# A change to a kernel

A Trainium2 kernel in raw Bass. Each change is traced through the code before it is run; then its result is given, and at the end why.

## The inputs

From the reference program:

~~~python
D_MODEL = 1024
BATCH = 1
SEQ = 1024
DEPTH = 2
N_EVEN = (DEPTH + 1) // 2
N_ODD = DEPTH // 2
MLA_HEADS = 8
MLA_NOPE = 64
MLA_ROPE = 32
MLA_V = 64
MLA_Q_RANK = 256
MLA_KV_RANK = 128
MLA_COLS = MLA_Q_RANK + MLA_KV_RANK + MLA_ROPE
MLA_SCALE = (MLA_NOPE + MLA_ROPE) ** -0.5
Q_BLOCK = 128
GDN_HEADS = 8
GDN_DK = 64
GDN_DV = 64
GDN_CONV = 4
GDN_CHUNK = 64
GDN_QKV = GDN_HEADS * (2 * GDN_DK + GDN_DV)
GDN_COLS = GDN_QKV + 2 * GDN_HEADS + GDN_HEADS * GDN_DV
HY_IN = MLA_COLS + GDN_COLS
HY_MIX = MLA_HEADS * MLA_V + GDN_HEADS * GDN_DV
RET_HEADS = 8
RET_DK = D_MODEL // RET_HEADS
RET_DV = 2 * D_MODEL // RET_HEADS
RET_CHUNK = 128
RET_IN = RET_HEADS * (2 * RET_DK + 2 * RET_DV)
RET_MIX = RET_HEADS * RET_DV
N_GROUPS = 4
EXPERTS_PER_GROUP = 8
N_EXPERTS = N_GROUPS * EXPERTS_PER_GROUP
TOP_K_IN_GROUP = 2
EXPERT_FF = 512
MOE_BLOCK = 128
ROPE_BASE = 10000.0
LN_EPS = 1e-5
RMS_EPS = 1e-6
DEEPNORM_ALPHA = (2.0 * DEPTH) ** 0.25
N_MOD = 6
~~~

The reference program's inputs, by name, type and shape:

~~~text
x: float32 [1, 1024, 1024]
c: float32 [1, 1024]
positions: int32 [1, 1024]
ada_w: float32 [2, 1024, 6144]
ada_b: float32 [2, 6144]
ln_mix_g: float32 [2, 1024]
ln_mix_b: float32 [2, 1024]
ln_ffn_g: float32 [2, 1024]
ln_ffn_b: float32 [2, 1024]
hy_w_in: float32 [1, 1024, 2480]
mla_q_norm: float32 [1, 256]
mla_w_uq: float32 [1, 256, 768]
mla_kv_norm: float32 [1, 128]
mla_w_ukv: float32 [1, 128, 1024]
gdn_conv_w: float32 [1, 4, 1536]
gdn_a_log: float32 [1, 8]
gdn_dt_bias: float32 [1, 8]
gdn_norm: float32 [1, 64]
hy_w_out: float32 [1, 1024, 1024]
ret_w_in: float32 [1, 1024, 6144]
ret_gn_g: float32 [1, 2048]
ret_gn_b: float32 [1, 2048]
ret_w_out: float32 [1, 2048, 1024]
moe_w_group: float32 [2, 1024, 4]
moe_b_group: float32 [2, 4]
moe_w_expert: float32 [2, 1024, 32]
moe_b_expert: float32 [2, 32]
moe_w_gate: float32 [2, 32, 1024, 512]
moe_w_up: float32 [2, 32, 1024, 512]
moe_w_down: float32 [2, 32, 512, 1024]
~~~

## The kernel

This version passes the check below. Parts that the changes do not touch are left out, as marked.

~~~python
import math
from contextlib import ExitStack
import numpy as np
import concourse.bass as bass
from concourse import mybir
from concourse.alu_op_type import AluOpType as ALU
P = 128
D = 1024
T = 1024
NT = T // P
KD = D // P
DEPTH = 2
# ... lines 13 to 27 left out
RDK, RDV = 128, 256
RET_MIX = HEADS * RDV
NG, EPG = 4, 8
NE = NG * EPG
# ... lines 32 to 37 stand in the diff
DVE_COLS = DVE_BANKS * 512
F32 = mybir.dt.float32
I32 = mybir.dt.int32
U32 = mybir.dt.uint32
ACT = mybir.ActivationFunctionType
AX = mybir.AxisListType
class Chain:
    def __init__(self, eng, sem, base=0):
        self.eng, self.sem, self.base, self.n = eng, sem, base, 0
    def mark(self, ins):
        ins.then_inc(self.sem, 1)
        self.n += 1
    def do(self, ins):
        self.mark(ins)
        self.eng.wait_ge(self.sem, self.base + self.n)
class Program:
    def __init__(self, nc, io):
        self.nc, self.io = nc, io
        self.keep = ExitStack()
    def sb(self, ctx, name, shape, dt=F32):
        return ctx.enter_context(self.nc.sbuf_tensor(name, shape, dt))
    def ps(self, ctx, name, shape, dt=F32):
        return ctx.enter_context(self.nc.psum_tensor(name, shape, dt))
    def sems(self, ctx, tag, *names):
        got = [self.nc.alloc_semaphore(f"{tag}_{n}") for n in names]
        def release():
            self.nc.clear_and_free_semaphores(got)
            self.nc.all_engine_barrier()
        ctx.callback(release)
        return got
def constants(g):
    nc, io = g.nc, g.io
    k = g.keep
    g.ident = g.sb(k, "ident", [P, P])
    g.ones = g.sb(k, "ones", [P, P])
    g.upto = g.sb(k, "upto", [P, P])
    g.before = g.sb(k, "before", [P, P])
# ... lines 75 to 82 left out
    with ExitStack() as ctx:
# ... lines 84 to 89 left out
        turn = g.sb(ctx, "turn", [P, NT, NFREQ])
# ... lines 91 to 102 left out
        w_in = g.sems(ctx, "c", *[f"w_in{i}" for i in range(4)])
# ... lines 104 to 245 left out
        x_in = g.sems(ctx, tag, *[f"x_in{i}" for i in range(4)])
        block = ctx.enter_context(nc.Block())
        shift, scale = g.mod[:, layer, 3 * which, :], g.mod[:, layer, 3 * which + 1, :]
# ... lines 249 to 267 left out
        def take(eng, half, out):
            for t in range(NT):
                n = 2 * t + half
                eng.wait_ge(turned, n + 1)
                for j in range(4):
                    kk = 4 * half + j
                    dst, src = g.hT[:, kk, t * P:(t + 1) * P], pt[n % 4][:, j * P:(j + 1) * P]
                    if half == 0:
                        ins = eng.activation(dst, src, ACT.Identity, bias=shift[:, kk:kk + 1],
                                             scale=scale[:, kk:kk + 1])
                    else:
                        ins = eng.tensor_scalar(dst, src, scale[:, kk:kk + 1], shift[:, kk:kk + 1],
                                                ALU.mult, ALU.add)
                ins.then_inc(out, 1)
# ... lines 282 to 287 left out
def bc(ap, shape):
    return ap.to_broadcast(list(shape))
def gdn_convolve(g, qkvT):
    nc, io = g.nc, g.io
# ... lines 292 to 299 left out
        w_in = g.sems(ctx, "gc", "w_in0", "w_in1")
# ... lines 301 to 348 left out
    nc, io = g.nc, g.io
# ... lines 350 to 500 left out
def attention(g, o):
    nc, io = g.nc, g.io
# ... lines 503 to 507 left out
    with ExitStack() as ctx:
# ... lines 509 to 511 left out
        qT = [g.sb(ctx, f"at_qT{u}", [QD, T]) for u in range(2)]
        kT = [g.sb(ctx, f"at_kT{u}", [QD, T]) for u in range(2)]
# ... lines 514 to 519 stand in the diff
        sc = [g.ps(ctx, f"at_s{u}", [P, T]) for u in range(2)]
        pt = [g.ps(ctx, f"at_pt{u}", [P, 512]) for u in range(2)]
        po = [g.ps(ctx, f"at_po{u}", [P, 512]) for u in range(2)]
        (w_in, krok, staged, kd, qd, kok, qok, scored, maxed, probs, turned, pTok, pv, topd, invd, normed, oTd, oTok) = g.sems(
# ... lines 524 to 526 left out
        PAIR = HEADS // 2
        @block.sync
# ... lines 529 to 536 stand in the diff
                    pool.wait_ge(kd, m * 2)
                    pool.wait_ge(qd, m * 2)
# ... lines 539 to 545 left out
        def _(pe):
            def scores(m, n):
# ... lines 548 to 550 left out
                end = (i + 1) * P
# ... lines 552 to 645 left out
    nc, io = g.nc, g.io
# ... lines 647 to 651 left out
        sb = lambda name, shape, dt=F32: g.sb(ctx, "dr_" + name, shape, dt)
# ... lines 653 to 693 left out
        S = dict(zip(names, g.sems(ctx, "dr", *names)))
# ... lines 695 to 1057 left out
                dve.tensor_tensor(osb[:, :, :], osb[:, :, :], col(ors[:, :], H, GD), ALU.mult).then_inc(S["yd"], 1)
                wait("yd", n * 2 + 1)
                gate = w4(o.gate[:, bass.ds(n, 1), :].rearrange("p a w -> p (a w)"))
                dve.tensor_tensor(osb[:, :, :], osb[:, :, :], gate, ALU.mult).then_inc(S["yd"], 1)
# ... lines 1062 to 1129 left out
    def __init__(self, g, ctx):
        self.mixT = g.sb(ctx, "mixT0", [P, KD, T])
        self.ab = g.sb(ctx, "gdn_ab", [P, NT, 2 * HEADS])
        self.gate = g.sb(ctx, "gdn_gate", [P, NT, HEADS * GD])
# ... lines 1134 to 1138 left out
class ResidualNorm:
    NZ, NX = 5, 4
    def __init__(self, g, ctx, tag, x_dram, out_dram, layer, gate, gain, bias):
        self.g, self.x_dram, self.out_dram = g, x_dram, out_dram
        self.gain_row, self.bias_row = gain, bias
        self.gate = g.mod[:, layer, gate, :]
        sb = lambda name, shape: g.sb(ctx, f"{tag}_{name}", shape)
        self.gate_b = sb("gate_b", [P, D])
        self.gain_b = sb("gain_b", [P, D])
        self.bias_b = sb("bias_b", [P, D])
        self.diag = sb("diag", [P, KD, P])
        self.x = [sb(f"x{i}", [P, D]) for i in range(self.NX)]
        self.z = [sb(f"z{i}", [P, D]) for i in range(self.NZ)]
        self.stats = sb("stats", [P, NT, 2, 6])
        self.mv = sb("mv", [P, NT, 2])
        self.rstd = sb("rstd", [P, NT])
        self.nmr = sb("nmr", [P, NT])
        names = "rows diagd gated gatec zmul zsum stat moments rooted rstdd nmrd normed gained done stored".split()
        self.S = dict(zip(names, g.sems(ctx, tag, *names)))
        self.x_in = g.sems(ctx, tag, *[f"x_in{i}" for i in range(self.NX)])
# ... lines 1159 to 1166 left out
    def store(self, sp, t):
        sp.wait_ge(self.S["done"], t + 1)
        sp.dma_start(self.out_dram[t * P:(t + 1) * P, :], self.z[t % self.NZ][:, :]).then_inc(self.S["stored"], 16)
# ... lines 1170 to 1179 left out
        for kk in range(KD):
# ... lines 1181 to 1184 left out
        for half in range(2):
# ... lines 1186 to 1201 left out
        S, z = self.S, self.z[t % self.NZ]
# ... lines 1203 to 1212 left out
        for half in range(2):
# ... lines 1214 to 1219 left out
        S, r = self.S, self.rstd[:, t:t + 1]
# ... lines 1221 to 1226 left out
        S, z = self.S, self.z[t % self.NZ]
# ... lines 1228 to 1232 left out
        S = self.S
# ... lines 1234 to 1243 left out
        S, z = self.S, self.z[t % self.NZ]
# ... lines 1245 to 1247 left out
        pool.tensor_tensor(z[:, :], z[:, :], self.bias_b[:, :], ALU.add).then_inc(S["done"], 1)
def mix_out(g, tag, mixT, nk, w, x_dram, out_dram, layer):
    nc, io = g.nc, g.io
# ... lines 1251 to 1253 left out
        py = [g.ps(ctx, f"{tag}_py{i}", [P, D]) for i in range(3)]
        proj, = g.sems(ctx, tag, "proj")
        w_in = g.sems(ctx, tag, *[f"w_in{i}" for i in range(nk // 4)])
# ... lines 1257 to 1290 left out
def retention(g, mixT):
    nc, io = g.nc, g.io
# ... lines 1293 to 1297 left out
    with ExitStack() as ctx:
        sb = lambda name, shape, dt=F32: g.sb(ctx, f"ret_{name}", shape, dt)
# ... lines 1300 to 1329 left out
        S = dict(zip(names, g.sems(ctx, "ret", *names)))
        w_in = g.sems(ctx, "ret", "w_in0", "w_in1")
# ... lines 1332 to 1334 left out
        at = off = 0
# ... lines 1336 to 1340 left out
        pairs = HEADS // 2
        before = lambda m, s: m * STEPS + max(s, 0)
        after = lambda m, s: m * STEPS + s + 1
# ... lines 1344 to 1396 left out
                def turn(s):
                    pe.wait_ge(S["roped"], m * 6 * STEPS + 6 * s + 6)
                    pe.wait_ge(S["turnc"], before(m, s))
                    for i in range(2):
                        mm = pe.transpose(p_turn[:, i * P:(i + 1) * P], qkr[s % 4][:, i, :], g.ident[:, :])
                    mm.then_inc(S["turned"], 1)
# ... lines 1403 to 1447 left out
                def take(s):
                    u, b = s // NT, s % 4
                    act.wait_ge(S["qkv"], after(m, s))
                    act.wait_ge(S["roped"], m * 6 * STEPS + max(6 * (s - 1), 0))
                    act.wait_ge(S["out"], before(m, s - 3))
                    act.copy(v[b][:, :], p_qkv[s % 2][:, QK:512])
                    for i in range(2):
                        ins = act.activation(qk[s % 2][:, i, :], p_qkv[s % 2][:, i * RDK:(i + 1) * RDK], ACT.Copy,
                                             scale=dp[:, i, bass.ds(m, 1), u])
                    ins.then_inc(S["taken"], 1)
# ... lines 1458 to 1489 left out
        def _(dve):
# ... lines 1491 to 1498 left out
            with dve.Fori(0, pairs) as m:
# ... lines 1500 to 1519 left out
                def finish(s):
                    u, t, st = s // NT, s % NT, state[s % 2]
# ... lines 1522 to 1531 left out
                def centre(s):
                    dve.wait_ge(S["roots"], after(m, s))
                    dve.wait_ge(S["back"], before(m, s - 3))
                    dve.tensor_scalar(z[s % 4][:, :], p_out[:, 0:RDV], mv[s % 2][:, 0:1], rstd[s % 2][:, 0:1],
                                      ALU.subtract, ALU.mult).then_inc(S["norms"], 1)
# ... lines 1537 to 1544 left out
                        mask(s - 1)
class Routing:
# ... lines 1547 to 1559 stand in the diff
        sb = lambda name, shape, dt=F32: g.sb(ctx, f"{tag}_{name}", shape, dt)
        w = sb("w", [P, KD, NR])
# ... lines 1562 to 1565 left out
        iota = sb("iota", [P, P])
        tok = sb("tok", [P, NT])
        gm, gs, gi, m1, m2, i1, i2, ex, tw = (sb(n, [P, NT]) for n in "gm gs gi m1 m2 i1 i2 ex tw".split())
        t4, g1h = sb("t4", [P, NT, NG]), sb("g1h", [P, NT, NG])
        t32 = sb("t32", [P, NT, NG, EPG])
        es, t8 = sb("es", [P, NT, EPG]), sb("t8", [P, NT, EPG])
# ... lines 1572 to 1578 stand in the diff
        lo_i, hi_i = sb("lo_i", [P, NT, 2], I32), sb("hi_i", [P, NT, 2], I32)
# ... lines 1580 to 1594 stand in the diff
        def _(sp):
            sp.dma_start(bias[:, 0:NG], io["moe_b_group"][layer].partition_broadcast(P)).then_inc(S["b_in"], 16)
            sp.dma_start(bias[:, NG:NR], io["moe_b_expert"][layer].partition_broadcast(P)).then_inc(S["b_in"], 16)
            with nc.allow_non_contiguous_dma(reason="the group logits' weights, 16 bytes a row"):
                sp.dma_start(w[:, :, 0:NG], io["moe_w_group"][layer].rearrange("(k p) n -> p k n", p=P))\
# ... lines 1600 to 1615 stand in the diff
            for t in range(NT):
# ... lines 1617 to 1619 left out
            mm.then_inc(S["logits"], 1)
            pe.wait_ge(S["onehot"], 1)
            pe.matmul(pr[:, 0:NT * NE], g.before[:, :], C[:, :, :], start=True, stop=False)
            pe.matmul(pr[:, 0:NT * NE], g.ones[:, :], Cp[:, 0:NT, :], start=False, stop=True)
            pe.matmul(pr[:, NT * NE:(NT + 1) * NE], g.ones[:, :], Cp[:, NT, :], start=True, stop=True)\
                .then_inc(S["ranked"], 1)
            for n in range(2 * NT):
                pe.wait_ge(S["hit"], 2 * n + 2)
                pe.matmul(pk[:, 0:NBLK], A[n % 2][:, :], B[n % 2][:, :], start=(n == 0), stop=(n == 2 * NT - 1))\
                    .then_inc(S["placed"], 1)
# ... lines 1630 to 1636 left out
        def _(dve):
            ch = Chain(dve, S["steps"])
            tt = lambda out, a, b, op: ch.do(dve.tensor_tensor(out, a, b, op))
            ts = lambda out, a, s1, s2, op0, op1=None: ch.do(
                dve.tensor_scalar(out, a, s1, s2, op0, op1) if op1 is not None else dve.tensor_scalar(out, a, s1, s2, op0))
            red = lambda out, a, op: ch.do(dve.tensor_reduce(out, a, AX.X, op))
# ... lines 1643 to 1661 left out
            dve.tensor_tensor(t4[:, :, :], G, c3(gm[:, :], NG), ALU.subtract).then_inc(S["grp"], 1)
# ... lines 1663 to 1673 left out
            dve.tensor_tensor(ex[:, :], m2[:, :], m1[:, :], ALU.subtract).then_inc(S["diff"], 1)
            dve.wait_ge(S["gexp"], 1)
            red(gs[:, :], t4[:, :, :], ALU.add)
            ch.do(dve.reciprocal(gs[:, :], gs[:, :]))
            dve.wait_ge(S["dexp"], 1)
            ts(tw[:, :], ex[:, :], 1.0, None, ALU.add)
            ch.do(dve.reciprocal(tw[:, :], tw[:, :]))
            tt(r.weight[:, :, 0], gs[:, :], tw[:, :], ALU.mult)
            tt(r.weight[:, :, 1], r.weight[:, :, 0], ex[:, :], ALU.mult)
# ... lines 1683 to 1688 stand in the diff
                tt(Cp[:, t + 1, :], Cp[:, t, :], C[:, t, :], ALU.add)
            dve.sem_inc(S["onehot"], 1)
# ... lines 1691 to 1707 stand in the diff
            ch.do(dve.tensor_copy(lo[:, :, :], lo_i[:, :, :]))
            ch.do(dve.tensor_copy(hi[:, :, :], hi_i[:, :, :]))
            for n in range(2 * NT):
                t, k = n // 2, n % 2
                if n >= 2:
                    dve.wait_ge(S["placed"], n - 1)
                dve.tensor_scalar(A[n % 2][:, :], iota[:, :], lo[:, t, k:k + 1], tok[:, t:t + 1], ALU.is_equal,
# ... lines 1715 to 1743 stand in the diff
        hs = [sb(f"hs{s}", [P, FH]) for s in range(2)]
        hid = [sb(f"hid{s}", [P, FH]) for s in range(2)]
        hidT = sb("hidT", [P, 2, KF // 2, 2, HALF])
        y = [sb(f"y{u}", [P, 2, DH]) for u in range(2)]
        px = [g.ps(ctx, f"{tag}_px{i}", [P, 512]) for i in range(2)]
# ... lines 1749 to 1918 stand in the diff
    with ExitStack() as ctx:
        rn = ResidualNorm(g, ctx, tag, x_dram, out_dram, layer, 5, io["ln_ffn_g"][layer], io["ln_ffn_b"][layer])
        rows = [[g.sb(ctx, f"{tag}_r{k}_{b}", [P, D]) for b in range(NR)] for k in range(2)]
        weights = g.sb(ctx, f"{tag}_weights", [P, NT, 2, P])
        py = [g.ps(ctx, f"{tag}_py{i}", [P, D]) for i in range(3)]
        weighed, summed = g.sems(ctx, tag, "weighed", "summed")
        r_in = g.sems(ctx, tag, *[f"r_in{b}" for b in range(NR)])
# ... lines 1926 to 1930 left out
        def _(pool):
            def gather(t):
                if t >= NR:
                    pool.wait_ge(summed, t - NR + 1)
                for k in range(2):
                    pool.indirect_dma_start(out=rows[k][t % NR][:, :], out_offset=None, in_=y_dram,
                                            in_offset=bass.IndirectOffsetOnAxis(ap=r.slot[:, t, k:k + 1], axis=0))\
                        .then_inc(r_in[t % NR], 16)
# ... lines 1939 to 1968 left out
        def _(act):
# ... lines 1970 to 1985 stand in the diff
def layer_1(g, x2, out):
    nc, io = g.nc, g.io
    x3 = nc.dram_tensor("x3", [T, D], F32).ap()
    with ExitStack() as mixer:
        mixT = g.sb(mixer, "mixT1", [P, RET_MIX // P, T])
        with ExitStack() as hctx:
            modulated(g, hctx, "mix1")
            modulate(g, "m1", x2, 1, 0)
            retention(g, mixT)
        mix_out(g, "mo1", mixT, RET_MIX // P, io["ret_w_out"][0], x2, x3, 1)
    moe(g, "f1", x3, out.rearrange("b s d -> (b s) d"), 1)
# ... lines 1997 to 2002 stand in the diff
            hctx = ExitStack()
            modulated(g, hctx, "mix0")
            modulate(g, "m0", x, 0, 0)
# ... lines 2006 to 2024 left out
def kernel(**inputs):
# ... lines 2026 to 2030 left out
    arrays, io = {}, {}
    for name in _INS:
        a = _np.ascontiguousarray(inputs[name])
        arrays[f"in_{name}_dram"] = a
        io[name] = nc.dram_tensor(f"in_{name}_dram", a.shape, _mybir.dt.from_np(a.dtype), kind="ExternalInput").ap()
# ... lines 2036 to 2039 left out
~~~

## The check

Each version is built for the chip and then run in the instruction-level simulator with its race detector on. The run must end, and the outputs must be finite and agree with the reference within bounds. A version can fail by a data race, a semaphore race, a deadlock, NaN or inf, wrong values, a read of memory that it has not written, or a refusal by the build. The simulator fills memory that was never written with NaN and refuses most reads of bytes that still belong to an earlier tile.

## Change 1, to the kernel above

~~~diff
--- before.py
+++ after.py
@@ -32,6 +32,7 @@
 FF = 512
 PAIRS = 2 * T
 NBLK = PAIRS // P + NE
+QUAD = 4
 NFREQ = RDK // 2
 PE_BANKS = 5
 DVE_BANKS = NMOD * D // 512 - PE_BANKS
@@ -514,6 +515,9 @@
         p = [g.sb(ctx, f"at_p{u}", [P, T]) for u in range(2)]
         pT = [g.sb(ctx, f"at_pT{u}", [P, NB, P]) for u in range(2)]
         otok = g.sb(ctx, "at_o", [P, NT, 2 * VD])
+        blank = g.sb(ctx, "at_blank", [P, D])
+        blanked, cleared = g.sems(ctx, "at", "blanked", "cleared")
+        spare = range(NE, NBLK)
         nmax = g.sb(ctx, "at_nmax", [P, NI])
         tot = g.sb(ctx, "at_tot", [P, NI])
         inv = g.sb(ctx, "at_inv", [P, NI])
@@ -529,8 +533,13 @@
         def _(sp):
             sp.dma_start(wk_all[:, :, :], io["mla_w_ukv"][0].rearrange("p (h n) -> p h n", h=HEADS)[:, :, 0:NOPE])\
                 .then_inc(w_in, 16)
+            sp.wait_ge(blanked, 1)
+            for i in spare:
+                sp.dma_start(g.y_dram[i * P:(i + 1) * P, :], blank[:, :]).then_inc(cleared, 16)
+            sp.wait_ge(cleared, 16 * len(spare))
         @block.gpsimd
         def _(pool):
+            pool.memset(blank[:, :], 0.0).then_inc(blanked, 1)
             pool.wait_ge(w_in, 16)
             with pool.Fori(0, PAIR) as m:
                 for u in range(2):
@@ -1547,13 +1556,12 @@
     def __init__(self, g, ctx, tag):
         self.weight = g.sb(ctx, f"{tag}_weight", [P, NT, 2])
         self.slot = g.sb(ctx, f"{tag}_slot", [P, NT, 2], I32)
-        self.token = g.sb(ctx, f"{tag}_token", [P, NBLK + 2], I32)
+        self.token = g.sb(ctx, f"{tag}_token", [P, NBLK + QUAD], I32)
         self.full = g.sb(ctx, f"{tag}_full", [1, NBLK], I32)
         self.expert = g.sb(ctx, f"{tag}_expert", [1, NBLK], I32)
-        self.used = g.sb(ctx, f"{tag}_used", [1, 1], I32)
-def route(g, tag, r, layer, y_dram=None):
+        self.used = g.sb(ctx, f"{tag}_used", [1, 2], I32)
+def route(g, tag, r, layer, ew):
     nc, io = g.nc, g.io
-    spare = range(PAIRS // P, NBLK) if y_dram is not None else ()
     NR = NG + NE
     BIG = 99.0
     with ExitStack() as ctx:
@@ -1572,7 +1580,8 @@
         O = [sb(f"O{i}", [P, NT, NE]) for i in range(2)]
         C = sb("C", [P, NT, NE])
         Cp = sb("Cp", [P, NT + 1, NE])
-        cnt, nb, cum, zero = (sb(n, [P, NE]) for n in "cnt nb cum zero".split())
+        cnt, nb, cum, zero, more = (sb(n, [P, NE]) for n in "cnt nb cum zero more".split())
+        rsel, far, eid = (sb(n, [P, NT, 2]) for n in "rsel far eid".split())
         rank = sb("rank", [P, NT, NE])
         st = sb("st", [P, NT, NE])
         slotf = sb("slotf", [P, NT, 2])
@@ -1580,15 +1589,15 @@
         lo, hi = sb("lo", [P, NT, 2]), sb("hi", [P, NT, 2])
         A = [sb(f"A{i}", [P, P]) for i in range(2)]
         B = [sb(f"B{i}", [P, NBLK]) for i in range(2)]
-        be = sb("be", [1, NBLK, NE])
+        NX = NBLK - NE
+        be = sb("be", [1, NX, NE])
         bes = sb("bes", [1, NBLK])
-        tokf = sb("tokf", [P, NBLK + 2])
+        tokf = sb("tokf", [P, NBLK + QUAD])
         usf = sb("usf", [1, 2])
         pl = g.ps(ctx, f"{tag}_pl", [P, 512])
         pr = g.ps(ctx, f"{tag}_pr", [P, 512])
         pk = g.ps(ctx, f"{tag}_pk", [P, 512])
-        blank = sb("blank", [P, D])
-        names = "w_in b_in blanked cleared iotas logits steps grp gexp diff dexp onehot ranked hit placed".split()
+        names = "w_in b_in iotas logits steps grp gexp diff dexp onehot ranked hit placed".split()
         S = dict(zip(names, g.sems(ctx, tag, *names)))
         block = ctx.enter_context(nc.Block())
         @block.sync
@@ -1600,16 +1609,11 @@
                     .then_inc(S["w_in"], 16)
                 sp.dma_start(w[:, :, NG:NR], io["moe_w_expert"][layer].rearrange("(k p) n -> p k n", p=P))\
                     .then_inc(S["w_in"], 16)
-            sp.wait_ge(S["blanked"], 1)
-            for i in spare:
-                sp.dma_start(y_dram[i * P:(i + 1) * P, :], blank[:, :]).then_inc(S["cleared"], 16)
-            if len(spare):
-                sp.wait_ge(S["cleared"], 16 * len(spare))
+            ew.first_loads(sp)
         @block.gpsimd
         def _(pool):
             pool.iota(iota_i[:, :], [[1, P]], base=0, channel_multiplier=0).then_inc(S["iotas"], 1)
             pool.iota(tok_i[:, :], [[P, NT]], base=1, channel_multiplier=1).then_inc(S["iotas"], 1)
-            pool.memset(blank[:, :], 0.0).then_inc(S["blanked"], 1)
         @block.tensor
         def _(pe):
             pe.wait_ge(S["w_in"], 32)
@@ -1683,6 +1687,7 @@
             for k, idx in enumerate((i1, i2)):
                 ch.do(dve.scalar_tensor_tensor(out=idx[:, :], in0=gi[:, :], scalar=float(EPG), in1=idx[:, :],
                                                op0=ALU.mult, op1=ALU.add))
+                ch.do(dve.tensor_copy(eid[:, :, k], idx[:, :]))
                 tt(O[k][:, :, :], bc(iota[:, 0:NE].unsqueeze(1), [P, NT, NE]), c3(idx[:, :], NE), ALU.is_equal)
             tt(C[:, :, :], O[0][:, :, :], O[1][:, :, :], ALU.add)
             for t in range(NT):
@@ -1691,17 +1696,24 @@
             dve.wait_ge(S["ranked"], 1)
             ch.do(dve.tensor_copy(rank[:, :, :].rearrange("p t e -> p (t e)"), pr[:, 0:NT * NE]))
             ch.do(dve.tensor_copy(cnt[:, :], pr[:, NT * NE:(NT + 1) * NE]))
-            ts(nb[:, :], cnt[:, :], 0.5, None, ALU.is_gt)
-            for m in range(1, T // P):
+            ts(nb[:, :], cnt[:, :], P + 0.5, None, ALU.is_gt)
+            for m in range(2, T // P):
                 ch.do(dve.scalar_tensor_tensor(out=nb[:, :], in0=cnt[:, :], scalar=m * P + 0.5, in1=nb[:, :],
                                                op0=ALU.is_gt, op1=ALU.add))
             ch.do(dve.tensor_tensor_scan(cum[:, :], nb[:, :], zero[:, :], 0.0, ALU.add, ALU.add))
-            tt(cnt[:, :], cum[:, :], nb[:, :], ALU.subtract)
-            ts(cnt[:, :], cnt[:, :], float(P), None, ALU.mult)
-            tt(rank[:, :, :], rank[:, :, :], bc(cnt[:, :].unsqueeze(1), [P, NT, NE]), ALU.add)
+            tt(more[:, :], cum[:, :], nb[:, :], ALU.subtract)
+            tt(more[:, :], more[:, :], iota[:, 0:NE], ALU.subtract)
+            ts(more[:, :], more[:, :], float(NE - 1), float(P), ALU.add, ALU.mult)
             for k in range(2):
                 tt(st[:, :, :], rank[:, :, :], O[k][:, :, :], ALU.mult)
-                red(slotf[:, :, k], st[:, :, :], ALU.add)
+                red(rsel[:, :, k], st[:, :, :], ALU.add)
+                tt(st[:, :, :], bc(more[:, :].unsqueeze(1), [P, NT, NE]), O[k][:, :, :], ALU.mult)
+                red(far[:, :, k], st[:, :, :], ALU.add)
+            ts(slotf[:, :, :], rsel[:, :, :], P - 0.5, None, ALU.is_gt)
+            tt(far[:, :, :], far[:, :, :], slotf[:, :, :], ALU.mult)
+            tt(rsel[:, :, :], rsel[:, :, :], far[:, :, :], ALU.add)
+            ch.do(dve.scalar_tensor_tensor(out=slotf[:, :, :], in0=eid[:, :, :], scalar=float(P), in1=rsel[:, :, :],
+                                           op0=ALU.mult, op1=ALU.add))
             ch.do(dve.tensor_copy(r.slot[:, :, :], slotf[:, :, :]))
             ts(lo_i[:, :, :], r.slot[:, :, :], P - 1, None, ALU.bitwise_and)
             ts(hi_i[:, :, :], r.slot[:, :, :], 7, None, ALU.arith_shift_right)
@@ -1715,29 +1727,56 @@
                                   ALU.mult).then_inc(S["hit"], 1)
                 dve.tensor_scalar(B[n % 2][:, :], iota[:, 0:NBLK], hi[:, t, k:k + 1], None, ALU.is_equal)\
                     .then_inc(S["hit"], 1)
-            tt(be[:, :, :], bc(iota[0:1, 0:NBLK].unsqueeze(2), [1, NBLK, NE]), bc(cum[0:1, :].unsqueeze(1), [1, NBLK, NE]),
+            tt(be[:, :, :], bc(iota[0:1, 0:NX].unsqueeze(2), [1, NX, NE]), bc(cum[0:1, :].unsqueeze(1), [1, NX, NE]),
                ALU.is_ge)
-            red(bes[:, :], be[:, :, :], ALU.add)
-            ts(bes[:, :], bes[:, :], float(NE - 1), None, ALU.min)
+            ch.do(dve.tensor_copy(bes[:, 0:NE], iota[0:1, 0:NE]))
+            red(bes[:, NE:NBLK], be[:, :, :], ALU.add)
+            ts(bes[:, NE:NBLK], bes[:, NE:NBLK], float(NE - 1), None, ALU.min)
             ch.do(dve.tensor_copy(r.expert[:, :], bes[:, :]))
-            ts(usf[:, 0:1], cum[0:1, NE - 1:NE], 0.5, 0.25, ALU.mult, ALU.add)
-            ch.do(dve.tensor_copy(r.used[:, :], usf[:, 0:1]))
+            for i in range(2):
+                ts(usf[:, i:i + 1], cum[0:1, NE - 1:NE], 1.0 / QUAD, NE / QUAD + 0.375 - i, ALU.mult, ALU.add)
+            ch.do(dve.tensor_copy(r.used[:, :], usf[:, :]))
             dve.wait_ge(S["placed"], 2 * NT)
             ts(r.full[:, :], pk[64:65, 0:NBLK], 0.5, None, ALU.is_gt)
             ch.do(dve.memset(tokf[:, :], 0.0))
             ts(tokf[:, 0:NBLK], pk[:, 0:NBLK], -1.0, 0.0, ALU.add, ALU.max)
             ch.do(dve.tensor_copy(r.token[:, :], tokf[:, :]))
-def experts(g, tag, r, x_dram, y_dram, layer):
+class ExpertWeights:
+    AHEAD = 3
+    def __init__(self, g, ctx, tag, layer):
+        io = g.io
+        self.g, self.ctx, self.tag = g, ctx, tag
+        self.gu = [g.sb(ctx, f"{tag}_gu{u}", [P, KD, 2, FF]) for u in range(self.AHEAD)]
+        self.d = [g.sb(ctx, f"{tag}_d{u}", [P, FF // P, D]) for u in range(2)]
+        self.gu_in = g.sems(ctx, tag, *[f"gu_in{u}" for u in range(QUAD)])
+        self.d_in = g.sems(ctx, tag, "d_in0", "d_in1")
+        self.gate_w = io["moe_w_gate"][layer].rearrange("e (k p) f -> e p k f", p=P)
+        self.up_w = io["moe_w_up"][layer].rearrange("e (k p) f -> e p k f", p=P)
+        self.down_w = io["moe_w_down"][layer].rearrange("e (k p) n -> e p k n", p=P)
+    def last_slot(self):
+        self.gu.append(self.g.sb(self.ctx, f"{self.tag}_gu{QUAD - 1}", [P, KD, 2, FF]))
+    def load_gu(self, sp, u, e):
+        one = lambda ap: ap.rearrange("a p k n -> (a p) k n")
+        sp.dma_start(self.gu[u][:, :, 0, :], one(self.gate_w[bass.ds(e, 1)])).then_inc(self.gu_in[u], 16)
+        sp.dma_start(self.gu[u][:, :, 1, :], one(self.up_w[bass.ds(e, 1)])).then_inc(self.gu_in[u], 16)
+    def load_d(self, sp, u, e):
+        sp.dma_start(self.d[u][:, :, :], self.down_w[bass.ds(e, 1)].rearrange("a p k n -> (a p) k n"))\
+            .then_inc(self.d_in[u], 16)
+    def first_loads(self, sp):
+        self.load_gu(sp, 0, 0)
+        self.load_gu(sp, 1, 1)
+        self.load_d(sp, 0, 0)
+        self.load_gu(sp, 2, 2)
+def experts(g, tag, r, ew, x_dram, y_dram, layer):
     nc, io = g.nc, g.io
     KF = FF // P
     HALF = P // 2
     FH, DH = FF // 2, D // 2
-    PAIRS_OF_BLOCKS = NBLK // 2
+    QUADS = NBLK // QUAD
     shift, scale = g.mod[:, layer, 3, :], g.mod[:, layer, 4, :]
+    ew.last_slot()
     with ExitStack() as ctx:
         sb = lambda name, shape, dt=F32: g.sb(ctx, f"{tag}_{name}", shape, dt)
-        wgu = [sb(f"wgu{u}", [P, KD, 2, FF]) for u in range(2)]
-        wd = [sb(f"wd{u}", [P, KF, D]) for u in range(2)]
         idx = [sb(f"idx{u}", [P, 1], I32) for u in range(2)]
         xg = [sb(f"xg{u}", [P, D]) for u in range(2)]
         xT = [sb(f"xT{u}", [P, KD, P]) for u in range(2)]
@@ -1749,170 +1788,238 @@
         pgu = [g.ps(ctx, f"{tag}_pgu{s}", [P, 512]) for s in range(2)]
         ph = g.ps(ctx, f"{tag}_ph", [P, 512])
         pd = [g.ps(ctx, f"{tag}_pd{s}", [P, 512]) for s in range(2)]
-        names = "xt_a xa xd silu_a silu_b hid_a hid_b ht hTd ya yb asked left".split()
+        names = "xt_a xt_b xa xd gu_a gu_b silu_a silu_b hid_a hid_b ht hTd down_a down_b ya yb asked left".split()
         S = dict(zip(names, g.sems(ctx, tag, *names)))
-        pairs = {n: g.sems(ctx, tag, n + "0", n + "1") for n in "idxd x_in gu_in d_in stored xt_b gu_a gu_b down_a down_b".split()}
+        pairs = {n: g.sems(ctx, tag, n + "0", n + "1") for n in "idxd x_in stored".split()}
         block = ctx.enter_context(nc.Block())
-        gate_w = io["moe_w_gate"][layer].rearrange("e (k p) f -> e p k f", p=P)
-        up_w = io["moe_w_up"][layer].rearrange("e (k p) f -> e p k f", p=P)
-        down_w = io["moe_w_down"][layer].rearrange("e (k p) n -> e p k n", p=P)
-        one = lambda ap: ap.rearrange("a p k n -> (a p) k n")
-        def pairs_used(eng):
-            return eng.value_load(r.used[0:1, 0:1], min_val=1, max_val=PAIRS_OF_BLOCKS)
-        def following(m, u):
-            return (m, 1) if u == 0 else (m + 1, 0)
+        def quads_used(eng):
+            return eng.value_load(r.used[0:1, 0:1], min_val=NE // QUAD, max_val=QUADS)
+        def quad_last(eng):
+            return eng.value_load(r.used[0:1, 1:2], min_val=NE // QUAD - 1, max_val=QUADS - 1)
+        def reach(eng, sem, value):
+            if not isinstance(value, int) or value > 0:
+                eng.wait_ge(sem, value)
+        expert = r.expert[:, :].rearrange("a (m u) -> a m u", u=QUAD)
+        full = r.full[:, :].rearrange("a (m u) -> a m u", u=QUAD)
+        def turns(m, u, ahead):
+            v = u + ahead
+            return (m * 2 + v // 2), v % 2
         @block.sync
         def _(sp):
-            ex = r.expert[:, :].rearrange("a (m u) -> a m u", u=2)
-            with sp.Fori(0, pairs_used(sp)) as m:
-                e = [sp.value_load(ex[0:1, bass.ds(m, 1), u], min_val=0, max_val=NE - 1) for u in range(2)]
-                for u in range(2):
-                    sp.wait_ge(pairs["gu_a"][u], m)
-                    sp.wait_ge(pairs["gu_b"][u], m)
-                    sp.dma_start(wgu[u][:, :, 0, :], one(gate_w[bass.ds(e[u], 1)])).then_inc(pairs["gu_in"][u], 16)
-                    sp.dma_start(wgu[u][:, :, 1, :], one(up_w[bass.ds(e[u], 1)])).then_inc(pairs["gu_in"][u], 16)
-                    sp.wait_ge(pairs["down_a"][u], m)
-                    sp.wait_ge(pairs["down_b"][u], m)
-                    sp.dma_start(wd[u][:, :, :], one(down_w[bass.ds(e[u], 1)])).then_inc(pairs["d_in"][u], 16)
+            def load_gu(m, u, e):
+                reach(sp, S["gu_a"], m * QUAD + (u - QUAD + 1))
+                reach(sp, S["gu_b"], m * QUAD + (u - QUAD + 1))
+                ew.load_gu(sp, u, e)
+            def load_d(m, u, e):
+                reach(sp, S["down_a"], m * QUAD + (u - 1))
+                reach(sp, S["down_b"], m * QUAD + (u - 1))
+                ew.load_d(sp, u % 2, e)
+            ew.load_gu(sp, QUAD - 1, QUAD - 1)
+            with sp.Fori(1, quads_used(sp)) as m:
+                now = [sp.value_load(expert[0:1, bass.ds(m, 1), u], min_val=0, max_val=NE - 1) for u in range(QUAD)]
+                old = [sp.value_load(expert[0:1, bass.ds(m - 1, 1), u], min_val=0, max_val=NE - 1) for u in range(1, QUAD)]
+                for u in range(QUAD):
+                    load_gu(m, u, now[u])
+                    if u < QUAD - 1:
+                        load_d(m - 1, u + 1, old[u])
+                    else:
+                        load_d(m, 0, now[0])
+            end = quad_last(sp)
+            for u in range(1, QUAD):
+                e = sp.value_load(expert[0:1, bass.ds(end, 1), u], min_val=0, max_val=NE - 1)
+                load_d(end, u, e)
         @block.gpsimd
         def _(pool):
-            tk = r.token[:, :].rearrange("p (m u) -> p m u", u=2)
+            tk = r.token[:, :].rearrange("p (m u) -> p m u", u=QUAD)
             def gather(m, u, col):
-                pool.tensor_copy(idx[u][:, :], col).then_inc(pairs["idxd"][u], 1)
-                pool.wait_ge(pairs["idxd"][u], m + 1)
+                k, b = turns(m, u, 0)
+                reach(pool, pairs["x_in"][b], k * 16)
+                reach(pool, S["xt_b"], m * QUAD + (u - 1))
+                pool.tensor_copy(idx[b][:, :], col).then_inc(pairs["idxd"][b], 1)
+                pool.wait_ge(pairs["idxd"][b], k + 1)
                 pool.sem_inc(S["asked"], 1)
-                pool.indirect_dma_start(out=xg[u][:, :], out_offset=None, in_=x_dram,
-                                        in_offset=bass.IndirectOffsetOnAxis(ap=idx[u][:, :], axis=0))\
-                    .then_inc(pairs["x_in"][u], 16)
-            gather(0, 0, tk[:, 0:1, 0])
-            with pool.Fori(0, pairs_used(pool)) as m:
-                for u in range(2):
-                    mn, un = following(m, u)
-                    pool.wait_ge(pairs["x_in"][un], mn * 16)
-                    pool.wait_ge(pairs["xt_b"][un], mn)
-                    gather(mn, un, tk[:, bass.ds(mn, 1), un])
+                pool.indirect_dma_start(out=xg[b][:, :], out_offset=None, in_=x_dram,
+                                        in_offset=bass.IndirectOffsetOnAxis(ap=idx[b][:, :], axis=0))\
+                    .then_inc(pairs["x_in"][b], 16)
+            for u in range(QUAD):
+                gather(0, u, tk[:, 0:1, u])
+            with pool.Fori(1, quads_used(pool)) as m:
+                for u in range(QUAD):
+                    gather(m, u, tk[:, bass.ds(m, 1), u])
+            end = quad_last(pool)
+            gather(end + 1, 0, tk[:, bass.ds(end + 1, 1), 0])
         @block.tensor
         def _(pe):
-            full = r.full[:, :].rearrange("a (m u) -> a m u", u=2)
-            def turn(m, u, first=False):
-                pe.wait_ge(pairs["x_in"][u], m * 16 + 16)
+            def turn(m, u):
+                k, b = turns(m, u, 0)
+                pe.wait_ge(pairs["x_in"][b], k * 16 + 16)
                 for half in range(2):
-                    if not first:
-                        pe.wait_ge(S["xd" if half else "xa"], m * 2 + u)
+                    reach(pe, S["xd" if half else "xa"], m * QUAD + u)
                     for j in range(4):
                         kk = 4 * half + j
-                        mm = pe.transpose(px[half][:, j * P:(j + 1) * P], xg[u][:, kk * P:(kk + 1) * P], g.ident[:, :])
-                    mm.then_inc(pairs["xt_b"][u] if half else S["xt_a"], 1)
+                        mm = pe.transpose(px[half][:, j * P:(j + 1) * P], xg[b][:, kk * P:(kk + 1) * P], g.ident[:, :])
+                    mm.then_inc(S["xt_b"] if half else S["xt_a"], 1)
             def gate_up(u, s):
                 for kk in range(KD):
                     for half in range(2):
-                        mm = pe.matmul(pgu[s][half * HALF:(half + 1) * HALF, :], xT[u][:, kk, s * HALF:(s + 1) * HALF],
-                                       wgu[u][:, kk, :, half * FH:(half + 1) * FH], start=(kk == 0),
+                        mm = pe.matmul(pgu[s][half * HALF:(half + 1) * HALF, :],
+                                       xT[u % 2][:, kk, s * HALF:(s + 1) * HALF],
+                                       ew.gu[u][:, kk, :, half * FH:(half + 1) * FH], start=(kk == 0),
                                        stop=(kk == KD - 1), skip_group_check=True)
                 return mm
+            def hid_turn(m, u):
+                reach(pe, S["hid_a"], m * QUAD + (u + 1))
+                reach(pe, S["hid_b"], m * QUAD + (u + 1))
+                reach(pe, S["hTd"], m * QUAD + u)
+                for s in range(2):
+                    for j in range(2):
+                        mm = pe.transpose(ph[:, (2 * s + j) * P:(2 * s + j + 1) * P], hid[s][:, j * P:(j + 1) * P],
+                                          g.ident[:, :])
+                mm.then_inc(S["ht"], 1)
             def down(u, s):
                 for k in range(KF):
                     for half in range(2):
                         mm = pe.matmul(pd[s][half * HALF:(half + 1) * HALF, :], hidT[:, s, k % 2, k // 2, :],
-                                       wd[u][:, k, half * DH:(half + 1) * DH], start=(k == 0), stop=(k == KF - 1),
+                                       ew.d[u % 2][:, k, half * DH:(half + 1) * DH], start=(k == 0), stop=(k == KF - 1),
                                        skip_group_check=True)
                 return mm
+            def downs(m, u, second):
+                k, b = turns(m, u, 0)
+                pe.wait_ge(ew.d_in[b], k * 16 + 16)
+                pe.wait_ge(S["hTd"], m * QUAD + (u + 1))
+                reach(pe, S["ya"], m * QUAD + u)
+                reach(pe, S["yb"], m * QUAD + u)
+                down(u, 0).then_inc(S["down_a"], 1)
+                with pe.If(second > 0):
+                    down(u, 1).then_inc(S["down_b"], 1)
+                with pe.Else():
+                    pe.sem_inc(S["down_b"], 1)
+            def gates(m, u, second):
+                pe.wait_ge(ew.gu_in[u], m * 32 + 32)
+                pe.wait_ge(S["xa"], m * QUAD + (u + 1))
+                pe.wait_ge(S["xd"], m * QUAD + (u + 1))
+                reach(pe, S["hid_a"], m * QUAD + u)
+                reach(pe, S["hid_b"], m * QUAD + u)
+                gate_up(u, 0).then_inc(S["gu_a"], 1)
+                with pe.If(second > 0):
+                    gate_up(u, 1).then_inc(S["gu_b"], 1)
+                with pe.Else():
+                    pe.sem_inc(S["gu_b"], 1)
+            def is_full(m, u):
+                return pe.value_load(full[0:1, bass.ds(m, 1), u], min_val=0, max_val=1)
             for bank in (pgu[1], pd[1]):
                 pe.matmul(bank[:, :], g.ident[:, :], g.cos[:, 0:8, :].rearrange("p t n -> p (t n)"), start=True, stop=True)
-            turn(0, 0, first=True)
-            with pe.Fori(0, pairs_used(pe)) as m:
-                second = [pe.value_load(full[0:1, bass.ds(m, 1), u], min_val=0, max_val=1) for u in range(2)]
-                for u in range(2):
-                    n = m * 2 + u
-                    pe.wait_ge(pairs["gu_in"][u], m * 32 + 32)
-                    pe.wait_ge(S["xa"], n + 1)
-                    pe.wait_ge(S["xd"], n + 1)
-                    pe.wait_ge(S["hid_a"], n)
-                    pe.wait_ge(S["hid_b"], n)
-                    gate_up(u, 0).then_inc(pairs["gu_a"][u], 1)
-                    with pe.If(second[u] > 0):
-                        gate_up(u, 1).then_inc(pairs["gu_b"][u], 1)
-                    with pe.Else():
-                        pe.sem_inc(pairs["gu_b"][u], 1)
-                    turn(*following(m, u))
-                    pe.wait_ge(S["hid_a"], n + 1)
-                    pe.wait_ge(S["hid_b"], n + 1)
-                    pe.wait_ge(S["hTd"], n)
-                    for s in range(2):
-                        for j in range(2):
-                            mm = pe.transpose(ph[:, (2 * s + j) * P:(2 * s + j + 1) * P], hid[s][:, j * P:(j + 1) * P],
-                                              g.ident[:, :])
-                    mm.then_inc(S["ht"], 1)
-                    pe.wait_ge(pairs["d_in"][u], m * 16 + 16)
-                    pe.wait_ge(S["hTd"], n + 1)
-                    pe.wait_ge(S["ya"], n)
-                    pe.wait_ge(S["yb"], n)
-                    down(u, 0).then_inc(pairs["down_a"][u], 1)
-                    with pe.If(second[u] > 0):
-                        down(u, 1).then_inc(pairs["down_b"][u], 1)
-                    with pe.Else():
-                        pe.sem_inc(pairs["down_b"][u], 1)
+            turn(0, 0)
+            second = [is_full(0, u) for u in range(QUAD)]
+            for u in range(QUAD):
+                gates(0, u, second[u])
+                if u:
+                    hid_turn(0, u - 1)
+                turn(*((0, u + 1) if u < QUAD - 1 else (1, 0)))
+                if u:
+                    downs(0, u - 1, second[u - 1])
+            with pe.Fori(1, quads_used(pe)) as m:
+                prior = is_full(m - 1, QUAD - 1)
+                second = [is_full(m, u) for u in range(QUAD)]
+                for u in range(QUAD):
+                    gates(m, u, second[u])
+                    hid_turn(*((m, u - 1) if u else (m - 1, QUAD - 1)))
+                    turn(*((m, u + 1) if u < QUAD - 1 else (m + 1, 0)))
+                    if u:
+                        downs(m, u - 1, second[u - 1])
+                    else:
+                        downs(m - 1, QUAD - 1, prior)
+            end = quad_last(pe)
+            hid_turn(end, QUAD - 1)
+            downs(end, QUAD - 1, is_full(end, QUAD - 1))
         @block.scalar
         def _(act):
-            yd = y_dram.rearrange("(m u s t) (c n) -> m u c t s n", u=2, s=2, t=HALF, c=2)
-            def take(m, u, first=False):
-                act.wait_ge(S["xt_a"], m * 2 + u + 1)
-                if not first:
-                    act.wait_ge(pairs["gu_b"][u], m)
+            yd = y_dram.rearrange("(k b s t) (c n) -> k b c t s n", b=2, s=2, t=HALF, c=2)
+            def take(m, u):
+                reach(act, S["xt_a"], m * QUAD + (u + 1))
+                reach(act, S["gu_a"], m * QUAD + (u - 1))
+                reach(act, S["gu_b"], m * QUAD + (u - 1))
                 for j in range(4):
-                    ins = act.activation(xT[u][:, j, :], px[0][:, j * P:(j + 1) * P], ACT.Identity,
+                    ins = act.activation(xT[u % 2][:, j, :], px[0][:, j * P:(j + 1) * P], ACT.Identity,
                                          bias=shift[:, j:j + 1], scale=scale[:, j:j + 1])
                 ins.then_inc(S["xa"], 1)
-            take(0, 0, first=True)
-            with act.Fori(0, pairs_used(act)) as m:
-                for u in range(2):
-                    n = m * 2 + u
-                    act.wait_ge(pairs["gu_a"][u], m + 1)
-                    act.wait_ge(S["hid_a"], n)
-                    act.activation(hs[0][:, :], pgu[0][:, 0:FH], ACT.Silu).then_inc(S["silu_a"], 1)
-                    act.wait_ge(pairs["gu_b"][u], m + 1)
-                    act.wait_ge(S["hid_b"], n)
-                    act.activation(hs[1][:, :], pgu[1][:, 0:FH], ACT.Silu).then_inc(S["silu_b"], 1)
-                    take(*following(m, u))
-                    act.wait_ge(pairs["down_a"][u], m + 1)
-                    act.wait_ge(pairs["stored"][u], m * 32)
-                    act.copy(y[u][:, 0, :], pd[0][:, :]).then_inc(S["ya"], 1)
-                    act.wait_ge(S["ya"], n + 1)
-                    act.wait_ge(S["yb"], n + 1)
-                    for c in range(2):
-                        act.dma_start(yd[bass.ds(m, 1), u, c].rearrange("a t s n -> (a t) s n"),
-                                      y[u][c * HALF:(c + 1) * HALF, :, :]).then_inc(pairs["stored"][u], 16)
-            n = pairs_used(act)
-            for u in range(2):
-                act.wait_ge(pairs["stored"][u], n * 32)
+            def silus(m, u):
+                act.wait_ge(S["gu_a"], m * QUAD + (u + 1))
+                reach(act, S["hid_a"], m * QUAD + u)
+                act.activation(hs[0][:, :], pgu[0][:, 0:FH], ACT.Silu).then_inc(S["silu_a"], 1)
+                act.wait_ge(S["gu_b"], m * QUAD + (u + 1))
+                reach(act, S["hid_b"], m * QUAD + u)
+                act.activation(hs[1][:, :], pgu[1][:, 0:FH], ACT.Silu).then_inc(S["silu_b"], 1)
+            def store(m, u):
+                k, b = turns(m, u, 0)
+                act.wait_ge(S["down_a"], m * QUAD + (u + 1))
+                reach(act, pairs["stored"][b], k * 32)
+                act.copy(y[b][:, 0, :], pd[0][:, :]).then_inc(S["ya"], 1)
+                act.wait_ge(S["ya"], m * QUAD + (u + 1))
+                act.wait_ge(S["yb"], m * QUAD + (u + 1))
+                for c in range(2):
+                    act.dma_start(yd[bass.ds(k, 1), b, c].rearrange("a t s n -> (a t) s n"),
+                                  y[b][c * HALF:(c + 1) * HALF, :, :]).then_inc(pairs["stored"][b], 16)
+            take(0, 0)
+            for u in range(QUAD):
+                silus(0, u)
+                take(*((0, u + 1) if u < QUAD - 1 else (1, 0)))
+                if u:
+                    store(0, u - 1)
+            with act.Fori(1, quads_used(act)) as m:
+                for u in range(QUAD):
+                    silus(m, u)
+                    take(*((m, u + 1) if u < QUAD - 1 else (m + 1, 0)))
+                    store(*((m, u - 1) if u else (m - 1, QUAD - 1)))
+            end = quad_last(act)
+            store(end, QUAD - 1)
+            for b in range(2):
+                act.wait_ge(pairs["stored"][b], end * 64 + 64)
             act.sem_inc(S["left"], 1)
         @block.vector
         def _(dve):
-            def take(m, u, first=False):
-                dve.wait_ge(pairs["xt_b"][u], m + 1)
-                if not first:
-                    dve.wait_ge(pairs["gu_b"][u], m)
+            def take(m, u):
+                reach(dve, S["xt_b"], m * QUAD + (u + 1))
+                reach(dve, S["gu_a"], m * QUAD + (u - 1))
+                reach(dve, S["gu_b"], m * QUAD + (u - 1))
                 for j in range(4):
-                    ins = dve.tensor_scalar(xT[u][:, 4 + j, :], px[1][:, j * P:(j + 1) * P], scale[:, 4 + j:5 + j],
+                    ins = dve.tensor_scalar(xT[u % 2][:, 4 + j, :], px[1][:, j * P:(j + 1) * P], scale[:, 4 + j:5 + j],
                                             shift[:, 4 + j:5 + j], ALU.mult, ALU.add)
                 ins.then_inc(S["xd"], 1)
-            take(0, 0, first=True)
-            with dve.Fori(0, pairs_used(dve)) as m:
-                for u in range(2):
-                    n = m * 2 + u
-                    for s, (silu, done) in enumerate((("silu_a", "hid_a"), ("silu_b", "hid_b"))):
-                        dve.wait_ge(S[silu], n + 1)
-                        dve.wait_ge(S["ht"], n)
-                        dve.tensor_tensor(hid[s][:, :], hs[s][:, :], pgu[s][:, FH:FF], ALU.mult).then_inc(S[done], 1)
-                    take(*following(m, u))
-                    dve.wait_ge(S["ht"], n + 1)
-                    dve.wait_ge(pairs["down_a"][1 - u], m + u)
-                    dve.wait_ge(pairs["down_b"][1 - u], m + u)
-                    dve.tensor_copy(hidT[:, :, :, :, :].rearrange("p s j h t -> p (s j h t)"), ph[:, :])\
-                        .then_inc(S["hTd"], 1)
-                    dve.wait_ge(pairs["down_b"][u], m + 1)
-                    dve.wait_ge(pairs["stored"][u], m * 32)
-                    dve.tensor_copy(y[u][:, 1, :], pd[1][:, :]).then_inc(S["yb"], 1)
+            def hidden(m, u):
+                for s, (silu, done) in enumerate((("silu_a", "hid_a"), ("silu_b", "hid_b"))):
+                    dve.wait_ge(S[silu], m * QUAD + (u + 1))
+                    reach(dve, S["ht"], m * QUAD + u)
+                    dve.tensor_tensor(hid[s][:, :], hs[s][:, :], pgu[s][:, FH:FF], ALU.mult).then_inc(S[done], 1)
+            def hid_copy(m, u):
+                dve.wait_ge(S["ht"], m * QUAD + (u + 1))
+                reach(dve, S["down_a"], m * QUAD + u)
+                reach(dve, S["down_b"], m * QUAD + u)
+                dve.tensor_copy(hidT[:, :, :, :, :].rearrange("p s j h t -> p (s j h t)"), ph[:, :])\
+                    .then_inc(S["hTd"], 1)
+            def half_copy(m, u):
+                k, b = turns(m, u, 0)
+                dve.wait_ge(S["down_b"], m * QUAD + (u + 1))
+                reach(dve, pairs["stored"][b], k * 32)
+                dve.tensor_copy(y[b][:, 1, :], pd[1][:, :]).then_inc(S["yb"], 1)
+            take(0, 0)
+            for u in range(QUAD):
+                if u:
+                    hid_copy(0, u - 1)
+                take(*((0, u + 1) if u < QUAD - 1 else (1, 0)))
+                hidden(0, u)
+                if u:
+                    half_copy(0, u - 1)
+            with dve.Fori(1, quads_used(dve)) as m:
+                for u in range(QUAD):
+                    back = (m, u - 1) if u else (m - 1, QUAD - 1)
+                    hid_copy(*back)
+                    take(*((m, u + 1) if u < QUAD - 1 else (m + 1, 0)))
+                    hidden(m, u)
+                    half_copy(*back)
+            end = quad_last(dve)
+            hid_copy(end, QUAD - 1)
+            half_copy(end, QUAD - 1)
 def combine(g, tag, r, y_dram, x_dram, out_dram, layer):
     nc, io = g.nc, g.io
     NR = 4
@@ -1970,16 +2077,15 @@
             rn.gate_copy(act, py[2])
             rn.scalar(act)
 def moe(g, tag, x_dram, out_dram, layer):
-    first = layer == 0
-    if first:
-        g.y_dram = g.nc.dram_tensor("expert_rows", [NBLK * P, D], F32).ap()
     with ExitStack() as ctx:
         r = Routing(g, ctx, tag)
-        with ExitStack() as hctx:
-            modulated(g, hctx, f"{tag}h")
-            modulate(g, f"{tag}m", x_dram, layer, 1)
-            route(g, f"{tag}r", r, layer, g.y_dram if first else None)
-        experts(g, f"{tag}e", r, x_dram, g.y_dram, layer)
+        with ExitStack() as ectx:
+            ew = ExpertWeights(g, ectx, f"{tag}w", layer)
+            with ExitStack() as hctx:
+                modulated(g, hctx, f"{tag}h")
+                modulate(g, f"{tag}m", x_dram, layer, 1)
+                route(g, f"{tag}r", r, layer, ew)
+            experts(g, f"{tag}e", r, ew, x_dram, g.y_dram, layer)
         combine(g, f"{tag}c", r, g.y_dram, x_dram, out_dram, layer)
 def modulated(g, ctx, tag):
     g.hT = ctx.enter_context(g.nc.sbuf_tensor(f"hT_{tag}", [P, KD, T], F32, side="right"))
@@ -1997,6 +2103,7 @@
 def build(nc, io, out):
     g = Program(nc, io)
     x = io["x"].rearrange("b s d -> (b s) d")
+    g.y_dram = nc.dram_tensor("expert_rows", [NBLK * P, D], F32).ap()
     with g.keep:
         constants(g)
         with ExitStack() as mixer:
~~~

### Trace

1. Hunks in diff order:
   - `QUAD = 4`.
   - `attention`: `blank` [P, D], semaphores `blanked` and `cleared`, a Pool memset, and 16 SP stores to `g.y_dram`.
   - `Routing`: `token` grows to 52 columns, `used` to [1, 2].
   - `route`: loses its clearing, gains `more`, `rsel`, `far`, `eid`; `be` shrinks to 16 rows; a new slot formula; SP calls `ew.first_loads`.
   - `ExpertWeights`: three then four `gu`, two `d`, semaphores `gu_in` ×4 and `d_in` ×2.
   - `experts`: all five queues rewritten for four blocks a trip, peeled first trip, skewed by one block.
   - `moe`, `build`: new nesting; `y_dram` made in `build`.

2. Clearing. SP issues the `w_in` load, then waits `blanked >= 1`. Pool's memset comes before `pool.wait_ge(w_in, 16)`, so there is no cycle. The 16 stores share `cleared`, but the only wait is for the full 256. Blocks 0 to 31 need no blanks if every expert's first block always runs, which steps 3 and 4 test. `blank` is freed only after the wait. `g.y_dram` is made before `attention` runs.

3. Slots. NBLK = 2048/128 + 32 = 48. `nb` counts thresholds 128.5, 256.5, up to 7·128+0.5, so cnt 128 gives 0, 129 gives 1, 1024 gives 7: blocks beyond the first. `more` = (cum − nb − e + 31)·128. For rank ≥ 128 the slot is 128e + rank + more = 128·(32 + cum_before) + (rank − 128), the extra region. For rank 127, `rsel > 127.5` is 0, so the slot is 128e + 127. Each new tile (`eid`, `rsel`, `far`, `more`) is written before its read, and each step goes through `ch.do`, which waits. Extras total at most 15, so 16 rows of `be` suffice. `bes[0:32]` is the iota and the rest counts experts with cum ≤ j, clamped to 31. Correct.

4. Trip count. `used[0]` = c/4 + 8.375 before the integer copy. Does that round up? The old `0.5*n + 0.25` acts as a ceiling only if the copy rounds to nearest. Then c = 0, 1, 2, 3, 4 give 8.375, 8.625, 8.875, 9.125, 9.375, thus 8, 9, 9, 9, 9. c = 15 gives 12.125, thus 12. `used[1]` is one less. Ranges 8..12 and 7..11 match `min_val` and `max_val`. `token` has 52/4 = 13 groups, so `end + 1` = 12 is in bounds, and its columns are zero from the memset.

5. Space in `experts`. `gu` is 8·2·512·4 = 32 KiB, four make 128 KiB; two `d` are 32 KiB; `xg`, `xT`, `y` 8 KiB each, `hs`, `hid`, `hidT` 2 KiB each: 30 KiB. That is 190 KiB against about 208 KiB usable by the Trainium skill's SBUF page, plus a few KiB of constants. During `route`: 96 + 32 + 32 for hT = 160 KiB plus small tiles; `gu3` is taken only after hT is released. The scratch of `modulate` and part of `attention` is left out, so those totals cannot be formed. PSUM: px 2, pgu 2, ph 1, pd 2, seven banks.

6. Early loads. `first_loads` leaves DMAs in flight past route's block. Are their bytes or semaphores released? `gu`, `d`, `gu_in` and `d_in` live in `ectx`, which outlives route's context. The contents suit blocks 0, 1, 2 because those are experts 0, 1, 2; `ew.load_gu(sp, 3, 3)` follows after `last_slot`. PE waits `ew.gu_in[u] >= 32` before use. Closed.

7. Weight ring. `load_gu(1, 0)` waits gu_a ≥ 1 and gu_b ≥ 1, so gates(0, 0) is finished. In general load n waits n − 3, and slot n%4 was last read by block n − 4. `load_d` for n waits down counts n − 1, and `d[n%2]` was last read by n − 2. m = 1 order: gu4, d1, gu5, d2, gu6, d3, gu7, d4. At m = 2: gu8, d5 (down ≥ 4), and so on. After the loop `load_d(end, 1..3)` gives the last three; each d is loaded once. PE waits 32 per `gu_in` turn and 16 per `d_in` turn, and the next load on that semaphore starts only after the consuming matmul, so later increments cannot satisfy an earlier wait.

8. Could SP and PE block each other? PE order: gates0, turn1, gates1, hid0, turn2, downs0, gates2, hid1, turn3, downs1. downs1 needs d1, queued behind gu4, which needs gates0: done. downs2 needs d2, behind gu5 (gates1) and down ≥ 1: done. In the loop downs3 needs d3, behind gu6 (gates2) and down ≥ 2. downs4 needs d4, behind gu7 (gates3) and down ≥ 3. All earlier in PE order.

9. ACT and DVE against PE. gates1 needs xa, xd ≥ 2 and hid ≥ 1. ACT does take0, silus0, take1; DVE does take0, take1, hidden0: satisfied by gates0 and turn1. hid0 needs hid ≥ 1; turn2 needs xa ≥ 2. downs0 needs hTd ≥ 1, and DVE's hid_copy0 needs only ht ≥ 1. ACT's store0 waits yb ≥ 1; DVE reaches half_copy0 after take2 and hidden1, which need turn2 and silus1, and ACT did silus1 and take2 before store0. Middle trip m = 5, u = 0, block 20: gates20, hid19, turn21, downs19; ACT silus20, take21, store19; DVE hid_copy19, take21, hidden20, half_copy19. Same pattern. Epilogue: hid and downs for the last block meet DVE's and ACT's tails.

10. Early `pe.sem_inc(S["gu_b"], 1)` in the Else. The Trainium skill's PSUM page says a sequencer increment may fire before earlier matmuls complete. Does any reader trust it alone? `take` waits both gu_a and gu_b; SP likewise; `hid_copy` and `load_d` wait both down semaphores. Readers on gu_b or down_b alone (silu of pgu[1], half_copy of pd[1]) read banks not written in that case. Can block n's increment stand in for block n − 1's? gates(n) first waits hid_b ≥ n, which follows silu's wait gu_b ≥ n; downs(n) waits yb ≥ n, which follows down_b ≥ n. Closed. The initial matmuls keep both banks finite.

11. Buffers. `xT[n%2]`: take waits gates n − 2. `xg[b]`: gather n waits xt_b ≥ n − 1. `idx[b]`: rewritten after x_in ≥ 16k. `px`: turn n waits xa, xd ≥ n. `pgu`: gates wait hid ≥ n, which follows silu and multiply. `ph`: hid_turn waits hTd ≥ n. `hid`: hidden waits ht ≥ n. `hidT`: copy waits down ≥ n. `pd`: downs wait ya, yb ≥ n. `y[b]`: both writers wait stored ≥ 32k. Zero waits for constants are skipped by `reach`.

12. Tails. The extra gather(end+1, 0) is consumed by turn(end+1, 0) and both takes in the last trip, so no DMA hangs over. Each `stored[b]` gains 64 per quad, matching `end * 64 + 64`. The view `(k b s t)` with k = 2m + u//2, b = u%2 is block 4m + u. An empty expert block gathers token 0, finite and unreferenced.

13. Riskiest is the reuse of a `gu` slot four blocks later, closed by `reach(sp, S["gu_a"], m * QUAD + (u - QUAD + 1))` with its gu_b twin. No fault is found; the remaining risk is space or registers in unprinted parts. The forecast is a pass.

Verdict before the run: it passes the check (chance of passing: 84 in 100).

### Result

The version passed the check. It also gave the right result on a Trainium2 chip.

## Why change 1 passed

A near version was refused by the build:

~~~text
negative_wait: it waits on a semaphore against a negative constant, or a register that may be negative, for which a chip waits for ever: leave such a wait out: ['Activation_tmp_13101', 'Activation_tmp_7016', 'DVE_tmp_13347', 'DVE_tmp_13357', 'DVE_tmp_7262', 'DVE_tmp_7272', 'PE_tmp_12786', 'PE_tmp_6701', 'Pool_tmp_11930', 'Pool_tmp_5845', 'SP_tmp_11735', 'SP_
~~~

From that version to this one (the hunks that bear on the fault; 6 others are left out):

~~~diff
--- before.py
+++ after.py
@@ -1552,5 +1560,5 @@
         self.full = g.sb(ctx, f"{tag}_full", [1, NBLK], I32)
         self.expert = g.sb(ctx, f"{tag}_expert", [1, NBLK], I32)
-        self.used = g.sb(ctx, f"{tag}_used", [1, 1], I32)
+        self.used = g.sb(ctx, f"{tag}_used", [1, 2], I32)
 def route(g, tag, r, layer, ew):
     nc, io = g.nc, g.io
@@ -1726,6 +1734,7 @@
             ts(bes[:, NE:NBLK], bes[:, NE:NBLK], float(NE - 1), None, ALU.min)
             ch.do(dve.tensor_copy(r.expert[:, :], bes[:, :]))
-            ts(usf[:, 0:1], cum[0:1, NE - 1:NE], 1.0 / QUAD, NE / QUAD + 0.375, ALU.mult, ALU.add)
-            ch.do(dve.tensor_copy(r.used[:, :], usf[:, 0:1]))
+            for i in range(2):
+                ts(usf[:, i:i + 1], cum[0:1, NE - 1:NE], 1.0 / QUAD, NE / QUAD + 0.375 - i, ALU.mult, ALU.add)
+            ch.do(dve.tensor_copy(r.used[:, :], usf[:, :]))
             dve.wait_ge(S["placed"], 2 * NT)
             ts(r.full[:, :], pk[64:65, 0:NBLK], 0.5, None, ALU.is_gt)
@@ -1786,4 +1795,6 @@
         def quads_used(eng):
             return eng.value_load(r.used[0:1, 0:1], min_val=NE // QUAD, max_val=QUADS)
+        def quad_last(eng):
+            return eng.value_load(r.used[0:1, 1:2], min_val=NE // QUAD - 1, max_val=QUADS - 1)
         def reach(eng, sem, value):
             if not isinstance(value, int) or value > 0:
@@ -1814,8 +1825,8 @@
                     else:
                         load_d(m, 0, now[0])
-            n = quads_used(sp)
+            end = quad_last(sp)
             for u in range(1, QUAD):
-                e = sp.value_load(expert[0:1, bass.ds(n - 1, 1), u], min_val=0, max_val=NE - 1)
-                load_d(n - 1, u, e)
+                e = sp.value_load(expert[0:1, bass.ds(end, 1), u], min_val=0, max_val=NE - 1)
+                load_d(end, u, e)
         @block.gpsimd
         def _(pool):
@@ -1835,6 +1847,6 @@
                 for u in range(QUAD):
                     gather(m, u, tk[:, bass.ds(m, 1), u])
-            n = quads_used(pool)
-            gather(n, 0, tk[:, bass.ds(n, 1), 0])
+            end = quad_last(pool)
+            gather(end + 1, 0, tk[:, bass.ds(end + 1, 1), 0])
         @block.tensor
         def _(pe):
@@ -1918,7 +1930,7 @@
                     else:
                         downs(m - 1, QUAD - 1, prior)
-            n = quads_used(pe)
-            hid_turn(n - 1, QUAD - 1)
-            downs(n - 1, QUAD - 1, is_full(n - 1, QUAD - 1))
+            end = quad_last(pe)
+            hid_turn(end, QUAD - 1)
+            downs(end, QUAD - 1, is_full(end, QUAD - 1))
         @block.scalar
         def _(act):
@@ -1960,8 +1972,9 @@
                     take(*((m, u + 1) if u < QUAD - 1 else (m + 1, 0)))
                     store(*((m, u - 1) if u else (m - 1, QUAD - 1)))
-            n = quads_used(act)
-            store(n - 1, QUAD - 1)
+            end = quad_last(act)
+            store(end, QUAD - 1)
             for b in range(2):
-                act.wait_ge(pairs["stored"][b], n * 64)
+                act.wait_ge(pairs["stored"][b], end * 64 + 64)
+            act.sem_inc(S["left"], 1)
         @block.vector
         def _(dve):
@@ -2005,7 +2018,7 @@
                     hidden(m, u)
                     half_copy(*back)
-            n = quads_used(dve)
-            hid_copy(n - 1, QUAD - 1)
-            half_copy(n - 1, QUAD - 1)
+            end = quad_last(dve)
+            hid_copy(end, QUAD - 1)
+            half_copy(end, QUAD - 1)
 def combine(g, tag, r, y_dram, x_dram, out_dram, layer):
     nc, io = g.nc, g.io
~~~

The rule comes from the message: no wait on a negative constant, or on a register that may be negative, for which a chip waits for ever. The rewrite subtracts in many of its waits, so this is a place where it could break.

Two things guard it. `reach` drops integer values of 0 or less, and the tails start from `quad_last`, loaded with `min_val=NE // QUAD - 1`, which is 7.

The near version used `n = quads_used(...)` and `n - 1` in the tails. Folded over n, its waits carry negative constants:
- Pool: `xt_b` at 4n − 1.
- PE: `hTd` at 4n − 1.
- ACT: `stored` at 64n − 32.
- DVE: `down_a` at 4n − 1 and `stored` at 64n − 32.

That is one form each for Pool, PE and ACT, and two for DVE. The message lists that many temporaries per engine in each of two number ranges, likely the two layers; the SP list is cut.

With `end` the same waits become 4·end + 3 and 64·end + 32, with no negative term. At run time n is at least 8, so the refused values were likely never negative; the builder did not credit that bound. How it tracks ranges is not printed. The loops keep `m * QUAD + (u - QUAD + 1)`, which is at least 1 because `Fori` starts at 1.

The trace in hindsight. The forecast was right. Steps 7 to 9 decided it: the ring counts and the queue orders recount correctly, and the pass agrees with them.

One risk was only grazed. Step 11 says `reach` skips zero waits for constants, but no step asked whether a register wait could count as negative, although step 4 gives the ranges 8..12 and 7..11 that matter.

Step 4 assumed that the integer copy rounds to nearest; the right result on the chip fits that. Step 5 left its totals open because of left-out lines, and the build settles that the space fits.

To carry over. When a loop is peeled and skewed, write out each wait value as a multiple of the register plus a constant, and check from the loop start or the `min_val` that it can be shown non-negative; a value derived by subtracting after the load may be refused even where it never goes below zero.
